# A change to a kernel

A Trainium2 kernel in Tile for eight cores. Each change is traced through the code before it is run; then its result is given, and at the end why.

## The inputs

From the reference program:

~~~python
D_MODEL = 1024
BATCH = 1
SEQ = 512
DEPTH = 1
N_BRANCH = 4
MIX_WIDTH = D_MODEL // N_BRANCH
EPS = 1e-6
Q_BLOCK = 128
A_HEAD_DIM = 64
A_HEADS = MIX_WIDTH // A_HEAD_DIM
IDX_HEADS = 8
IDX_DIM = 32
TOPK_MAX = 256
POOL_WINDOWS = (2, 4, 8, 16)
POOL_GROUPS = len(POOL_WINDOWS)
POOL_GROUP_DIM = MIX_WIDTH // POOL_GROUPS
GMLP_CHUNK = 128
GMLP_GROUPS = 4
GMLP_GROUP_DIM = MIX_WIDTH // GMLP_GROUPS
SB_HEAD_DIM = 64
SB_HEADS = MIX_WIDTH // SB_HEAD_DIM
D_FF = ((8 * D_MODEL + 3 * 256 - 1) // (3 * 256)) * 256
SPLIT_SIZES = (
    MIX_WIDTH, MIX_WIDTH, MIX_WIDTH,
    IDX_HEADS * IDX_DIM,
    IDX_DIM,
    IDX_HEADS,
    MIX_WIDTH,
    MIX_WIDTH, MIX_WIDTH,
    MIX_WIDTH, MIX_WIDTH, MIX_WIDTH,
    N_BRANCH * D_MODEL,
)
D_IN = sum(SPLIT_SIZES)
kernel_name = "hybrid_gated_dsa_pool_gmlp_stickbreak"
_drawn_inputs = setup_float32
def setup_float32(seed: int = 0) -> dict:
    key = jax.random.key(0)
    ks = jax.random.split(key, 17)
    f32 = jnp.float32
    def nrm(k, shape, s):
        return jax.random.normal(k, shape, f32) * s
    return {
        "x": nrm(ks[0], (BATCH, SEQ, D_MODEL), 1.0),
        "mix_norm": 1.0 + nrm(ks[1], (DEPTH, D_MODEL), 0.05),
        "w_in": nrm(ks[2], (DEPTH, D_MODEL, D_IN), D_MODEL ** -0.5),
        "attn_q_norm": 1.0 + nrm(ks[3], (DEPTH, A_HEAD_DIM), 0.05),
        "attn_k_norm": 1.0 + nrm(ks[4], (DEPTH, A_HEAD_DIM), 0.05),
        "pool_w": nrm(ks[5], (DEPTH, POOL_GROUPS, POOL_GROUP_DIM, POOL_GROUP_DIM), POOL_GROUP_DIM ** -0.5),
        "pool_scale": 1.0 + nrm(ks[6], (DEPTH, MIX_WIDTH), 0.05),
        "gmlp_norm": 1.0 + nrm(ks[7], (DEPTH, MIX_WIDTH), 0.05),
        "gmlp_w_s": nrm(ks[8], (DEPTH, GMLP_GROUPS, GMLP_CHUNK, GMLP_CHUNK), GMLP_CHUNK ** -0.5),
        "gmlp_b": 1.0 + nrm(ks[9], (DEPTH, GMLP_GROUPS, GMLP_CHUNK), 0.1),
        "w_branch": nrm(ks[10], (DEPTH, N_BRANCH, MIX_WIDTH, D_MODEL), MIX_WIDTH ** -0.5),
        "w_out": nrm(ks[11], (DEPTH, D_MODEL, D_MODEL), D_MODEL ** -0.5),
        "ffn_norm": 1.0 + nrm(ks[12], (DEPTH, D_MODEL), 0.05),
        "w_ffn_gate": nrm(ks[13], (DEPTH, D_MODEL, D_FF), D_MODEL ** -0.5),
        "w_ffn_up": nrm(ks[14], (DEPTH, D_MODEL, D_FF), D_MODEL ** -0.5),
        "w_ffn_down": nrm(ks[15], (DEPTH, D_FF, D_MODEL), D_FF ** -0.5),
    }
def setup_float32(seed=0):
    import zlib
    import numpy as np
    out = dict(_drawn_inputs(seed))
    spreads = {}
    factors = {'attn_q_norm': 8.0,
     'attn_k_norm': 8.0,
     'gmlp_norm': 5.109,
     'pool_scale': 3.996,
     'gmlp_b': 2.821,
     'ffn_norm': 3.755}
    for name, (base, spread) in spreads.items():
        noise = np.random.default_rng([zlib.crc32(name.encode()), seed]).standard_normal(out[name].shape)
        drawn = base * np.exp(spread * noise) if base else spread * noise
        out[name] = __import__('jax').numpy.asarray(drawn.astype(out[name].dtype))
    for name, factor in factors.items():
        out[name] = (out[name] * factor).astype(out[name].dtype)
    return out
def setup_inputs():
    return {k: jnp.asarray(v).astype(jnp.bfloat16) for k, v in setup_float32(0).items()}
~~~

## The kernel

This version passes the check below.

~~~python
import ml_dtypes
import numpy as np
import concourse.bass as bass
from concourse import mybir
BF = mybir.dt.bfloat16
F32 = mybir.dt.float32
AF = mybir.ActivationFunctionType
ALU = mybir.AluOpType
AX = mybir.AxisListType
G8 = [list(range(8))]
S, D = 512, 1024
BIG = 1e30
EPS = 1e-6
def input_shard_spec():
    c8 = ("core_a", "core_b", "hbm")
    return {
        "x": (None, c8, None),
        "w_ffn_gate": (None, None, c8),
        "w_ffn_up": (None, None, c8),
        "w_ffn_down": (None, c8, None),
    }
def _consts():
    eye = np.eye(128, dtype=np.float32)
    i64 = np.eye(64, dtype=np.float32)
    s = np.arange(128)
    parts = {}
    parts["neg_ge"] = -(s[:, None] >= s[None, :]).astype(np.float32)
    parts["le"] = (s[:, None] <= s[None, :]).astype(np.float32)
    sel = np.zeros((128, 2, 32), np.float32)
    for r in range(8):
        for i in range(16):
            for c in range(2):
                sel[16 * r + i, c, 16 * c + i] = 1.0
    parts["sel"] = sel.reshape(128, 64)
    off, o = {}, 0
    for k, v in parts.items():
        off[k] = (o, v.shape[1])
        o += v.shape[1]
    cb = np.concatenate(list(parts.values()), axis=1).astype(ml_dtypes.bfloat16)
    stk = np.block([[i64, i64], [i64, i64]]).astype(np.float32)
    fold = np.tile(np.eye(32), (4, 1))
    cf = np.concatenate([stk, fold], axis=1).astype(np.float32)
    poolm = np.zeros((8, 128, 3, 128), np.float32)
    for r in range(8):
        w = (2, 4, 8, 16)[r // 2]
        d = s[None, :] - s[:, None]
        inw = ((d >= 0) & (d < w)).astype(np.float32)
        poolm[r, :, 0] = inw / np.minimum(s + 1, w)[None, :] - eye
        poolm[r, :, 1] = inw / w - eye
        d2 = d + 128
        poolm[r, :, 2] = (d2 < w).astype(np.float32) / w
    poolm = poolm.reshape(8, 128, 384)
    bias = np.zeros((8, 128, 256), np.float64)
    sp = np.arange(512)
    for r in range(8):
        t = 64 * r + np.arange(64)
        order = -(2.0 ** (-100.0 + sp // 128)) * (1.0 + (sp % 128) / 128.0)
        full = np.where(sp[None, :] > t[:, None], -BIG * (1.0 + sp[None, :] // 4 / 128.0), order[None, :])
        bias[r, :64] = full[:, :256]
        bias[r, 64:] = full[:, 256:]
    return cb, off, cf, poolm.astype(ml_dtypes.bfloat16), bias.astype(ml_dtypes.bfloat16)
def kernel(tc, ins, outs):
    nc = tc.nc
    cb_np, coff, cf_np, poolm_np, bias_np = _consts()
    cb_d = nc.inline_tensor(cb_np, name="kc_bf")
    cf_d = nc.inline_tensor(cf_np, name="kc_f32")
    poolm_d = nc.inline_tensor(poolm_np, name="kc_pool")
    ident_d = nc.inline_tensor(np.eye(128, dtype=np.float32).astype(ml_dtypes.bfloat16), name="kc_id")
    bias_d = nc.inline_tensor(bias_np, name="kc_bias")
    x_d = ins["x"][0]
    win = ins["w_in"][0]
    wbr = ins["w_branch"][0]
    tpid = nc.tensor.partition_id()
    todd = nc.tensor.snap(tpid % 2)
    gpid = nc.gpsimd.partition_id()
    gpair = nc.gpsimd.snap(gpid // 2)
    godd = nc.gpsimd.snap(gpid % 2)
    ghalf = nc.gpsimd.snap(gpid // 4)
    vpid = nc.vector.partition_id()
    vodd = nc.vector.snap(vpid % 2)
    from contextlib import ExitStack
    with ExitStack() as es:
        cst = es.enter_context(tc.sbuf_pool(name="cst", bufs=1))
        wk = es.enter_context(tc.sbuf_pool(name="wk", bufs=1))
        tmp = es.enter_context(tc.sbuf_pool(name="tmp", bufs=2))
        psp = es.enter_context(tc.psum_pool(name="psp", bufs=6))
        psl = es.enter_context(tc.psum_pool(name="psl", bufs=1))
        es.enter_context(tc.manual_schedule())
        def T(shape, dt, name, pool=wk, tag=None):
            return pool.tile(shape, dt, name=name, tag=tag or name)
        def P(shape, dt=F32):
            return psp.tile(shape, dt, name="bank")
        def PL(shape, tag, dt=F32):
            return psl.tile(shape, dt, name=tag, tag=tag)
        def dma(out, in_, q=None):
            (q or nc.sync).dma_start(out=out, in_=in_)
        gate_t = T([1, 32], BF, "gate_t")
        ngate = [0]
        def gate(ap):
            i = ngate[0]
            ngate[0] += 1
            dma(gate_t[0:1, i : i + 1], ap)
        class Xchg:
            def __init__(self, shared, n):
                self.cm = tc.collective(replica_groups=G8, shared_outs=shared, sems=n)
                self.cc = self.cm.__enter__()
                self.i = 0
            def send(self, out, in_, **kw):
                sem = self.cc.sems[self.i]
                self.i += 1
                inc = self.cc.remote_dma_broadcast_einops(out, in_, remote_sem=sem, **kw)
                self.cc.wait_inc(sem, inc, acquire=[out])
            def send_all(self, pairs, **kw):
                sem = self.cc.sems[self.i]
                self.i += 1
                inc = sum(self.cc.remote_dma_broadcast_einops(o, i, remote_sem=sem, **kw) for o, i in pairs)
                self.cc.wait_inc(sem, inc, acquire=[o for o, _ in pairs])
            def close(self):
                self.cm.__exit__(None, None, None)
        def tables(name):
            nc.scalar.preload_act_table_set(name)
        def act(out, in_, f, **kw):
            nc.scalar.activation(out, in_, f, **kw)
        mm = nc.tensor.matmul
        V = nc.vector
        NLE = "natural_log_exp_and_others"
        def w_cols(c0, n):
            return win[:, c0 : c0 + n].rearrange("(k p) c -> p k c", p=128)
        def w_dyn(c0, n):
            return win[:, bass.ds(c0, n)].rearrange("(k p) c -> p k c", p=128)
        x_own = T([64, D], BF, "x_own")
        dma(x_own[:], x_d)
        ident = T([128, 128], BF, "ident", cst)
        dma(ident[:], ident_d[:, :], nc.scalar)
        gm8 = T([8, 128], BF, "gm8")
        dma(gm8[:], ins["mix_norm"][0].rearrange("(k p) -> k p", p=128))
        cf = T([128, 160], F32, "cf", cst)
        dma(cf[:], cf_d[:, :], nc.scalar)
        w_idx = T([128, 8, 296], BF, "w_idx", tag="W1")
        dma(w_idx[:, :, 256:296], w_cols(1024, 40))
        dma(w_idx[:, :, 0:256], w_cols(768, 256))
        tables(NLE)
        pid = nc.sync.partition_id()
        pair = nc.sync.snap(pid // 2)
        odd = nc.sync.snap(pid % 2)
        wDqk = T([128, 8, 2, 64], BF, "wDqk")
        dma(wDqk[:, :, 0, :], w_dyn(1832 + pair * 64, 64))
        dma(wDqk[:, :, 1, :], w_dyn(2088 + pair * 64, 64))
        bias_t = T([128, 256], BF, "bias_t")
        dma(bias_t[:], bias_d[bass.ds(pid, 1), :, :].rearrange("o p c -> (o p) c"))
        wVP = T([128, 8, 128], BF, "wVP")
        dma(wVP[:, :, 0:32], w_dyn(2344 + pid * 32, 32))
        poolm = T([128, 3, 128], BF, "poolm")
        dma(poolm[:], poolm_d[bass.ds(pid, 1), :, :].rearrange("o p (a c) -> (o p) a c", a=3))
        cb = T([128, cb_np.shape[1]], BF, "cb", cst)
        made = {}
        def C(k, rows=128):
            if k in made:
                return made[k][0:rows, :]
            o, n = coff[k]
            return cb[0:rows, o : o + n]
        G = nc.gpsimd
        prm = T([16, 128], BF, "prm")
        G.memset(prm[:], 0.0)
        mhalf = T([128, 16], F32, "mhalf", cst)
        G.memset(mhalf[:], -0.5)
        dma(prm[0:8, :], ins["ffn_norm"][0].rearrange("(k p) -> k p", p=128), G)
        for h in range(2):
            dma(prm[8:9, 64 * h : 64 * h + 64], ins[("attn_k_norm", "attn_q_norm")[h]][0].unsqueeze(0), G)
        srt = T([128, 130], F32, "srt")
        swp = T([128, 130], F32, "swp")
        mn = T([128, 130], F32, "mn")
        G.memset(srt[:, 0:1], 3e38)
        G.memset(swp[:, 0:1], 3e38)
        G.memset(mn[:, 129:130], -0.1 * BIG)
        for nme in ("neg_one", "blk64", "stk_neg0", "stk_neg1"):
            made[nme] = T([128, 128], BF, nme, cst)
        G.memset(made["neg_one"][:], -1.0)
        G.memset(made["blk64"][:], 0.0)
        for h in range(2):
            hs_ = slice(64 * h, 64 * h + 64)
            G.memset(made["blk64"][hs_, hs_], 1.0)
            G.memset(made[f"stk_neg{h}"][:], 0.0)
        wsrc = T([128, S], BF, "wsrc", cst)
        V.memset(wsrc[:], 0.0)
        epst = T([128, 1], F32, "epst", cst)
        V.memset(epst[:], EPS)
        eK = T([128, 8, 2, 64], BF, "eK")
        hT = T([128, 8, 8, 64], BF, "hT", tag="hT")
        eKA = T([128, 8, 256], BF, "eKA")
        eV = T([128, 4, 8, 32], BF, "eV")
        eBD = T([128, 4, S], BF, "eBD")
        eC = T([128, 8, 128], BF, "eC")
        eMB = [T([128, 8, 32], BF, f"eMB{h}") for h in range(2)]
        eMG = [T([128, 8, 32], BF, f"eMG{h}") for h in range(2)]
        eQ = T([128, 8, 64], BF, "eQ")
        eH = [T([128, 8, 2, 4, 32], BF, f"eH{h}") for h in range(2)]
        eR = [T([128, 8, 2, 16], F32, f"eR{h}") for h in range(2)]
        rT = [T([128, 2], F32, f"rT{h}") for h in range(2)]
        eYa = T([128, 4, D], BF, "eYa")
        eO0 = T([128, 8, 256], BF, "eO0")
        eO = T([64, 8, 512], BF, "eO")
        X1 = Xchg(
            [
                eK[:], hT[:], eKA[:], eQ[:], eV[:], eBD[:], eC[:], eMB[0][:], eMB[1][:], eMG[0][:], eMG[1][:],
                eH[0][:], eH[1][:], eR[0][:], eR[1][:], rT[0][:], rT[1][:], eYa[:], eO0[:], eO[:],
            ],
            29,
        )
        X2 = X3 = X1
        def warm(cnt, n=S, dyn=False):
            dm = PL([128, S], "L1")
            for i in range(cnt):
                mm(dm[:, 0:n], lhsT=wsrc[:, 0:128], rhs=wsrc[:, 0:n], start=True, stop=True)
                if dyn and i == 4:
                    mm(dm[:, 0:4], lhsT=wsrc[:, 0:128], rhs=wsrc[:, bass.ds(todd * 4, 4)], start=True, stop=True)
        warm(6, dyn=True)
        dma(prm[11:12, 0:32], ins["pool_scale"][0][bass.ds(pid * 32, 32)].unsqueeze(0))
        dma(prm[9:10, :], ins["gmlp_norm"][0][bass.ds(odd * 128, 128)].unsqueeze(0))
        junk = T([128, D], BF, "junk")
        sso = T([64, 1], F32, "sso")
        act(junk[0:64, :], x_own[:], AF.Square, accum_out=sso[:])
        pgm = P([128, 8], BF)
        nc.tensor.transpose(pgm[:], gm8[:], ident[0:8, 0:8])
        gmx = T([128, 8], F32, "gmx")
        V.tensor_copy(gmx[:], pgm[:])
        ptx = P([128, 8, 64], BF)
        for k in range(8):
            nc.tensor.transpose(ptx[:, k, :], x_own[:, 128 * k : 128 * k + 128], ident[0:64, 0:64])
        xf = T([128, 8, 64], F32, "xf")
        xh = T([128, 8, 64], BF, "xh")
        xl = T([128, 8, 64], BF, "xl")
        hs = [slice(4 * h, 4 * h + 4) for h in range(2)]
        warm(3, 256)
        for sl in hs:
            V.tensor_tensor(xf[:, sl], ptx[:, sl], gmx[:, sl].unsqueeze(2).to_broadcast([128, 4, 64]), ALU.mult)
        prs_ = P([128, 65])
        mm(prs_[:, 0:64], lhsT=sso[:].to_broadcast([64, 128]), rhs=cf[0:64, 0:64], start=True, stop=True)
        mm(prs_[:, 64:65], lhsT=cf[0:64, 0:128], rhs=sso[:], start=True, stop=True)
        act(xh[:, hs[0]], xf[:, hs[0]], AF.Copy)
        act(xh[:, hs[1]], xf[:, hs[1]], AF.Copy)
        rb = T([128, 65], F32, "rb")
        act(rb[:], prs_[:], AF.Ln, scale=1.0 / D, bias=epst[:])
        act(rb[:], rb[:], AF.Exp, scale=-0.5)
        for sl in hs:
            V.tensor_tensor(xl[:, sl], xf[:, sl], xh[:, sl], ALU.subtract)
        hn = T([128, 8, 64], BF, "hn")
        G.tensor_tensor(hn[:], xf[:], rb[:, 0:64].unsqueeze(1).to_broadcast([128, 8, 64]), ALU.mult)
        pkI = P([128, 64])
        n = 0
        for xx in (xh, xl):
            for k in range(8):
                for q in range(4):
                    mm(
                        pkI[32 * q : 32 * q + 32, :], lhsT=w_idx[:, k, 256:288], rhs=xx[:, k, :], start=n == 0,
                        stop=n == 15, tile_position=(0, 32 * q), skip_group_check=True,
                    )
                n += 1
        kf = T([128, 64], F32, "kf")
        V.tensor_tensor(kf[:], pkI[:], rb[:, 0:64], ALU.mult)
        kI = T([128, 2, 64], BF, "kI")
        V.tensor_tensor(kI[:, 0, :], pkI[:], rb[:, 0:64], ALU.mult)
        V.tensor_tensor(kI[:, 1, :], kf[:], kI[:, 0, :], ALU.subtract)
        X1.send(eK[:], kI[:], repeat="R p a f -> S p R a f")
        X1.send(hT[:], hn[:], repeat="R p k t -> S p R k t")
        for h in range(2):
            hs_ = slice(64 * h, 64 * h + 64)
            for c in range(2):
                G.tensor_scalar(
                    made[f"stk_neg{h}"][hs_, 64 * c : 64 * c + 64], ident[hs_, hs_], -BIG, None, ALU.mult
                )
        gate(kI[0:1, 1, 0:1])
        wkq = T([128, 8, 128], BF, "wkq")
        dma(wkq[:, :, 0:64], w_dyn(256 + pair * 64, 64))
        dma(wkq[:, :, 64:128], w_dyn(pair * 64, 64))
        dma(wVP[:, :, 32:96], w_dyn(1064 + pair * 64, 64))
        dma(wVP[:, :, 96:128], w_dyn(512 + pid * 32, 32))
        dma(cb[:], cb_d[:, :])
        wgv = T([128, 8, 256], BF, "wgv")
        dma(wgv[:], w_cols(1576, 256))
        wgu = T([128, 8, 128], BF, "wgu")
        dma(wgu[:], w_dyn(1320 + odd * 128, 128))
        wgrp = T([64, 32], BF, "wgrp")
        dma(wgrp[:], ins["pool_w"][0][bass.ds(pair, 1), :, bass.ds(odd * 32, 32)].rearrange("o c d -> (o c) d"))
        ws = T([128, 2, 128], BF, "ws")
        dma(ws[:], ins["gmlp_w_s"][0][bass.ds(odd * 2, 2)].rearrange("g (t j) s -> (g t) j s", j=2))
        bsm = T([1, 2, 128], BF, "bsm")
        dma(bsm[:], ins["gmlp_b"][0][bass.ds(odd * 2, 2), :].unsqueeze(0))
        wg = T([128, 8, 4, 128], BF, "wg")
        def load_wg(n):
            dma(wg[:, :, n, :], w_dyn(2600 + n * 1024 + pid * 128, 128))
        load_wg(1)
        wbBD = T([128, 4, 128], BF, "wbBD")
        for b in range(2):
            for h in range(2):
                dma(
                    wbBD[:, 2 * b + h, :],
                    wbr[1 + 2 * b].rearrange("(r h i) d -> r h i d", h=2, i=16)[:, h, :, bass.ds(pid * 128, 128)],
                )
        wbC = T([128, 2, 128], BF, "wbC")
        xo = T([128, 2, 256], BF, "xo")
        wbA = T([128, 2, D], BF, "wbA")
        wo = T([128, 8, D], BF, "wo")
        wor = ins["w_out"][0].rearrange("(k p) d -> p k d", p=128)
        def load_wo(b):
            dma(wo[:, 2 * b : 2 * b + 2], wor[:, 2 * b : 2 * b + 2])
        wGU = T([128, 8, 704], BF, "wGU")
        wdn = T([128, 3, D], BF, "wdn", tag="wdn")
        pq = P([128, 2, 64])
        for c in range(2):
            n = 0
            for xx in (xh, xl):
                for k in range(8):
                    mm(
                        pq[:, c, :], lhsT=w_idx[:, k, c * 128 : c * 128 + 128], rhs=xx[:, k, :],
                        start=n == 0, stop=n == 15,
                    )
                    n += 1
        qIh = T([128, 2, 64], BF, "qIh")
        qf = T([128, 2, 64], F32, "qf")
        V.tensor_tensor(qf[:], pq[:], rb[:, 0:64].unsqueeze(1).to_broadcast([128, 2, 64]), ALU.mult)
        act(qIh[:], qf[:], AF.Copy)
        qIl = T([128, 2, 64], BF, "qIl")
        V.tensor_tensor(qIl[:], qf[:], qIh[:], ALU.subtract)
        pw = P([128, 8])
        for hh in range(2):
            n = 0
            for xx in (xh, xl):
                for k in range(8):
                    mm(
                        pw[64 * hh : 64 * hh + 64, :], lhsT=xx[:, k, :], rhs=w_idx[:, k, 288:296],
                        start=n == 0, stop=n == 15,
                    )
                    n += 1
        wsc = T([128, 4], F32, "wsc")
        for hh in range(2):
            sl = slice(64 * hh, 64 * hh + 64)
            V.tensor_scalar(wsc[sl, :], pw[sl, hh::2], rb[sl, 64:65], None, ALU.mult)
        sdg = T([128, 4, 64], F32, "sdg")
        V.tensor_tensor(
            sdg[:], cf[:, 0:64].unsqueeze(1).to_broadcast([128, 4, 64]),
            wsc[:].unsqueeze(2).to_broadcast([128, 4, 64]), ALU.mult,
        )
        psco = PL([128, 256], "L0")
        rls = []
        def head_sum(n, w_, rl):
            for hf in range(2):
                mm(
                    psco[64 * hf : 64 * hf + 64, :], lhsT=w_, rhs=rl[:, 256 * hf : 256 * hf + 256],
                    start=n == 0, stop=n == 2, skip_group_check=True,
                )
        for j in range(4):
            pz = P([128, S])
            for n, (qa, b) in enumerate(((qIh, 0), (qIl, 0), (qIh, 1))):
                for hh in range(2):
                    c, g = (2 * j + hh) // 4, (2 * j + hh) % 4
                    mm(
                        pz[64 * hh : 64 * hh + 64, :],
                        lhsT=qa[32 * g : 32 * g + 32, c, :],
                        rhs=eK[32 * g : 32 * g + 32, :, b, :],
                        start=n == 0,
                        stop=n == 2,
                    )
            rl = T([128, S], F32, f"rl{j}")
            if j % 2 == 0:
                act(rl[:], pz[:], AF.Relu)
            elif j == 1:
                V.tensor_scalar(rl[:], pz[:], 0.0, None, ALU.max)
            else:
                V.tensor_scalar(rl[:], pz[:], 0.0, wsc[:, 3:4], ALU.max, ALU.mult)
            rls.append(rl)
        rl23 = T([128, S], F32, "rl23")
        V.scalar_tensor_tensor(rl23[:], rls[2][:], wsc[:, 2:3], rls[3][:], ALU.mult, ALU.add)
        head_sum(0, sdg[:, 0, :], rls[0])
        head_sum(1, sdg[:, 1, :], rls[1])
        pqD = P([128, S])
        def qk_mm(ks):
            for k in ks:
                mm(
                    pqD[:], lhsT=wDqk[:, k].rearrange("p a b -> p (a b)"), rhs=hT[:, :, k, :], start=k == 0,
                    stop=k == 7,
                )
        qk_mm(range(0, 2))
        head_sum(2, cf[:, 0:64], rl23)
        sc0 = T([128, 256], F32, "sc0")
        V.tensor_tensor(sc0[:], psco[:], bias_t[:], ALU.add)
        qk_mm(range(2, 8))
        qD = T([64, S], BF, "qD")
        act(qD[:], pqD[0:64, :], AF.Copy, scale=0.125)
        kD = T([64, S], BF, "kD")
        act(kD[:], pqD[64:128, :], AF.Copy)
        pprm = P([128, 16], BF)
        nc.tensor.transpose(pprm[:], prm[:], ident[0:16, 0:16])
        prf = T([128, 16], F32, "prf")
        act(prf[:], pprm[:], AF.Copy)
        gff, psc, bmg = prf[:, 0:8], prf[0:32, 11:12], prf[:, 9:10]
        gkq = T([128, 1], F32, "gkq")
        G.tensor_copy(gkq[0:64, :], prf[0:64, 8:9])
        G.tensor_scalar(gkq[64:128, :], prf[64:128, 8:9], 0.125, None, ALU.mult)
        scw = T([128, 256], F32, "scw")
        rnd = [0]
        def topk(cnt):
            for _ in range(cnt):
                r = rnd[0]
                rnd[0] += 1
                cur = sc0 if r == 0 else scw
                V.max(out=srt[:, 8 * r + 1 : 8 * r + 9], in_=cur[:])
                if r < 15:
                    V.match_replace(
                        out=scw[:], in_to_replace=srt[:, 8 * r + 1 : 8 * r + 9], in_values=cur[:], imm_value=-3e38
                    )
        pkq = PL([128, 256], "L1")
        for k in range(8):
            mm(
                pkq[:].rearrange("p (r t) -> p r t", r=4), lhsT=wkq[:, k, :],
                rhs=hT[:, bass.ds(todd * 4, 4), k, :], start=k == 0, stop=k == 7,
            )
        sqa = T([128, 256], BF, "sqa")
        act(sqa[:], pkq[:], AF.Square)
        kqg = T([128, 256], F32, "kqg", tag="sdg")
        act(kqg[:], pkq[:], AF.Copy, scale=gkq[:])
        pvp = P([128, 4, 128])
        def v_pool(c):
            for k in range(8):
                for j in range(2):
                    mm(
                        pvp[64 * j : 64 * j + 64, c, :], lhsT=hT[:, 2 * c + j, k, :], rhs=wVP[:, k, :],
                        start=k == 0, stop=k == 7,
                    )
        v_pool(0)
        v_pool(1)
        pss = P([128, 256])
        mm(pss[:], lhsT=C("blk64"), rhs=sqa[:], start=True, stop=True)
        v_pool(2)
        v_pool(3)
        lna = T([128, 256], F32, "lna")
        act(lna[:], pss[:], AF.Ln, scale=1.0 / 64, bias=epst[:])
        act(lna[:], lna[:], AF.Exp, scale=-0.5)
        topk(5)
        hTc = T([128, 8, 128], BF, "hTc")
        G.tensor_copy(hTc[:].rearrange("p k (r t) -> p r k t", r=2), hT[:, bass.ds(gpair * 2, 2), :, :])
        kq = T([128, 2, 256], BF, "kq")
        G.tensor_tensor(kq[:, 0, :], kqg[:], lna[:], ALU.mult)
        tables("softplus")
        vD = T([128, 4, 32], BF, "vD")
        act(vD[:], pvp[:, :, 0:32], AF.Copy)
        vA = T([128, 4, 32], BF, "vA")
        act(vA[:], pvp[:, :, 96:128], AF.Copy)
        pin = T([128, 4, 64], BF, "pin")
        act(pin[:], pvp[:, :, 32:96], AF.Copy)
        X2.send(eKA[0:64], kq[0:64, 0, :], repeat="R p f -> S p R f")
        X2.send(eV[:], vA[:], repeat="R p c d -> S p c R d")
        G.tensor_copy(kq[64:128, 1, :], kq[64:128, 0, :])
        X2.send(
            eQ[0:64], kq[64:128].rearrange("p a (r t) -> p (a r) t", r=4), rearrange="R p S f -> S p R f"
        )
        gate(kq[0:1, 0, 255:256])
        load_wg(3)
        load_wg(2)
        dma(wbC[:], wbr[2].rearrange("(c p) d -> p c d", p=128)[:, :, bass.ds(pid * 128, 128)])
        load_wg(0)
        dma(wbA[:], wbr[0].rearrange("(c p) d -> p c d", p=128))
        dma(wo[:, 0], wor[:, 0])
        def causal(ap):
            G.affine_select(
                out=ap, in_=ap, pattern=[[1, 128]], compare_op=ALU.is_ge, fill=0.0, base=-1, channel_multiplier=-1
            )
        pzs, sps = [], []
        for i in range(4):
            t0 = 128 * i
            pz = P([128, S])
            mm(pz[:, t0:], lhsT=kD[:, t0 : t0 + 128], rhs=qD[:, t0:], start=True, stop=False, skip_group_check=True)
            sp_ = T([128, S], BF, f"spD{i}")
            act(sp_[:, t0:], pz[:, t0:], AF.Softplus)
            causal(sp_[:, t0 : t0 + 128])
            pzs.append(pz)
            sps.append(sp_)
        tg = {}
        def gate_mm(n, ks=range(8), pg=None):
            pg = pg or P([128, S])
            for k in ks:
                mm(pg[:], lhsT=wg[:, k, n, :], rhs=hT[:, :, k, :], start=k == 0, stop=k == 7)
            return pg
        def gate_act(n, pg):
            tg[n] = T([128, S], F32, f"tg{n}", tag=f"rl{n}")
            act(tg[n][:], pg[:], AF.Tanh, scale=0.5)
        tables("gelu_apprx_tanh_and_others")
        pgvu = PL([128, 512], "L0")
        pgv, pgu = pgvu[:, 0:256], pgvu[:, 256:384]
        for k in range(8):
            mm(pgv, lhsT=hTc[:, k, :], rhs=wgv[:, k, :], start=k == 0, stop=k == 7)
        for k in range(8):
            mm(pgu, lhsT=wgu[:, k, :], rhs=hTc[:, k, :], start=k == 0, stop=k == 7)
        for g in range(2):
            mm(
                pgvu[64 * g : 64 * g + 64, 384:512], lhsT=made["neg_one"][0:1, 0:64], rhs=bsm[:, g, :], start=True,
                stop=True, skip_group_check=True,
            )
        gv = T([128, 256], F32, "gv")
        gsum = T([128, 2], F32, "gsum")
        act(gv[:], pgv, AF.Gelu_apprx_tanh, accum_out=gsum[:, 0:1])
        nmean = T([128, 1], F32, "nmean")
        uT = T([128, 128], F32, "uT")
        act(uT[:], pgu, AF.Gelu_apprx_tanh)
        bb = T([128, 128], BF, "bb")
        act(bb[:], pgvu[:, 384:512], AF.Copy, scale=-1.0)
        tables("exp_and_others")
        pws = PL([128, 2, 128], "L1", BF)
        for j in range(2):
            nc.tensor.transpose(pws[:, j, :], ws[:, j, :], ident[:])
        pg1 = gate_mm(1, range(0, 2))
        aD = []
        for i in range(4):
            t0 = 128 * i
            pz = pzs[i]
            mm(pz[:, t0:], lhsT=C("neg_ge"), rhs=sps[i][:, t0:], start=False, stop=i == 3, skip_group_check=True)
            for j in range(i + 1, 4):
                mm(
                    pz[:, 128 * j :], lhsT=C("neg_one"), rhs=sps[j][:, 128 * j :], start=False, stop=j == 3,
                    skip_group_check=True,
                )
            a_ = T([128, S], BF, f"aD{i}")
            act(a_[:, t0:], pz[:, t0:], AF.Exp)
            aD.append(a_)
        topk(5)
        wsT = T([128, 2, 128], BF, "wsT")
        V.tensor_tensor(
            wsT[:].rearrange("p g (t j) -> p g j t", j=2), pws[:].rearrange("p j (g t) -> p g j t", g=2),
            C("le").rearrange("p (t j) -> p j t", j=2).unsqueeze(1).to_broadcast([128, 2, 2, 64]), ALU.mult,
        )
        G.tensor_scalar(nmean[:], gsum[:, 0:1], -1.0 / 256, None, ALU.mult)
        qA = T([64, 4, 64], BF, "qA")
        G.tensor_copy(
            qA[:].unsqueeze(2),
            eQ[0:64].rearrange("p (h b) t -> p h b t", b=2)[:, :, bass.ds(ghalf, 1), :],
        )
        for i in range(4):
            causal(aD[i][:, 128 * i : 128 * i + 128])
        topk(5)
        gate_mm(1, range(2, 8), pg1)
        ppl = P([64, S])
        for c in range(4):
            t0 = 128 * c
            mm(ppl[:, t0 : t0 + 128], lhsT=pin[:, c, :], rhs=poolm[:, min(c, 1), :], start=True, stop=c == 0)
            if c:
                mm(ppl[:, t0 : t0 + 128], lhsT=pin[:, c - 1, :], rhs=poolm[:, 2, :], start=False, stop=True)
        pld = T([64, S], BF, "pld")
        act(pld[:], ppl[:], AF.Copy)
        act(junk[:, 0:256], gv[:], AF.Square, bias=nmean[:], accum_out=gsum[:, 1:2])
        lnr = T([128, 1], F32, "lnr")
        G.tensor_scalar(lnr[:], gsum[:, 1:2], 1.0 / 256, EPS, ALU.mult, ALU.add)
        G.tensor_tensor(lnr[:], lnr[:], mhalf[:, 0:1], ALU.pow)
        vn = T([128, 128], BF, "vn")
        G.tensor_scalar(vn[:], gv[:, bass.ds(godd * 128, 128)], nmean[:], lnr[:], ALU.add, ALU.mult)
        pls = []
        for c in range(2):
            pl = PL([128, S], f"L{c}")
            for hh in range(2):
                h = 2 * c + hh
                mm(
                    pl[64 * hh : 64 * hh + 64, :], lhsT=qA[:, h, :],
                    rhs=eKA[0:64, 2 * h : 2 * h + 2, :].rearrange("p r t -> p (r t)"),
                    start=True, stop=False, skip_group_check=True,
                )
            pls.append(pl)
        po = P([32, S])
        for i in range(4):
            t0 = 128 * i
            mm(po[:, t0:], lhsT=vD[:, i, :], rhs=aD[i][:, t0:], start=i == 0, stop=i == 3, skip_group_check=True)
        oBD = T([64, S], BF, "oBD")
        act(oBD[32:64, :], po[:], AF.Copy)
        py = P([32, S])
        mm(py[:], lhsT=wgrp[:], rhs=pld[:], start=True, stop=True)
        act(oBD[0:32, :], py[:], AF.Copy, scale=psc)
        X2.send_all(
            [(eBD[:, i, :], oBD[16 * i : 16 * i + 16, :]) for i in range(4)], repeat="R p f -> S (R p) f"
        )
        gate(oBD[0:1, 511:512])
        dma(wo[:, 1], wor[:, 1])
        for hh in range(2):
            act(swp[64 * hh : 64 * hh + 64, 1:121], srt[64 - 64 * hh : 128 - 64 * hh, 1:121], AF.Copy)
        gate_act(1, pg1)
        gate_act(3, gate_mm(3))
        pmx = P([128, 128])
        for g in range(2):
            mm(
                pmx[64 * g : 64 * g + 64, :], lhsT=vn[:, 64 * g : 64 * g + 64], rhs=wsT[:, g, :], start=True,
                stop=True,
            )
        topk(1)
        for hh in range(2):
            V.tensor_copy(swp[64 * hh : 64 * hh + 64, 121:129], srt[64 - 64 * hh : 128 - 64 * hh, 121:129])
        V.tensor_tensor(mn[:, 0:129], srt[:, 0:129], swp[:, 128::-1], ALU.min)
        thr = T([128, 1], F32, "thr")
        V.reduce_max(thr[:], mn[:], axis=AX.X)
        nm = T([128, 256], BF, "nm")
        V.tensor_scalar(nm[:], sc0[:], thr[:], None, ALU.is_lt)
        for c in range(2):
            for hf in range(2):
                mm(
                    pls[c][:, 256 * hf : 256 * hf + 256], lhsT=C(f"stk_neg{hf}"), rhs=nm[:],
                    start=False, stop=True, skip_group_check=True,
                )
        oC = T([128, 128], BF, "oC")
        oC32 = T([128, 128], F32, "oC32")
        V.scalar_tensor_tensor(oC32[:], pmx[:], bmg, bb[:], ALU.mult, ALU.add)
        V.tensor_tensor(oC[:], oC32[:], uT[:], ALU.mult)
        X2.send(eC[:], oC[:], repeat="R p f -> S p R f")
        gate(nm[0:1, 0:1])
        load_wo(1)
        nmx = T([128, 2], F32, "nmx")
        den = T([128, 2], F32, "den")
        prs, dgs = [], []
        for c in range(2):
            V.tensor_reduce(nmx[:, c : c + 1], pls[c][:], axis=AX.X, op=ALU.max, negate=True)
        tg2 = T([128, 2, 8, 32], F32, "tg2", tag="rl2")
        def half_gate(n, th, ks=range(8), pg=None):
            pg = pg or P([128, 8, 32])
            for k in ks:
                mm(pg[:], lhsT=wg[:, k, n, :], rhs=hT[:, :, k, 32 * th : 32 * th + 32], start=k == 0, stop=k == 7)
            return pg
        pg2 = half_gate(2, 0)
        for c in range(2):
            pr_ = T([128, S], BF, f"pr{c}")
            act(pr_[:], pls[c][:], AF.Exp, bias=nmx[:, c : c + 1], accum_out=den[:, c : c + 1])
            prs.append(pr_)
            if c == 0:
                gate(pr_[0:1, 0:1])
                load_wo(2)
                dma(wo[:, 6], wor[:, 6])
        mgs = T([128, 3, S], BF, "mgs", tag="W1")
        def half(ap, th):
            return ap.rearrange("p (a h b) -> p a h b", a=8, h=2)[:, :, th]
        def merge(i, n, pr):
            V.scalar_tensor_tensor(mgs[:, i, :], tg[n][:], 1.0, pr[:], ALU.add, ALU.mult)
        act(tg2[:, 0], pg2[:], AF.Tanh, scale=0.5)
        pB = P([128, S])
        pD = P([128, S])
        for pr, o in ((pB, 0), (pD, 2)):
            for i in range(2):
                mm(pr[:], lhsT=wbBD[:, o + i, :], rhs=eBD[:, o + i, :], start=i == 0, stop=i == 1)
        for c in range(2):
            rden = T([128, 1], F32, f"rden{c}")
            V.reciprocal(rden[:], den[:, c : c + 1])
            dg = T([128, 128], BF, f"dg{c}")
            V.tensor_scalar(dg[:], ident[:], rden[:], None, ALU.mult)
            dgs.append(dg)
        merge(0, 1, pB)
        merge(1, 3, pD)
        mg3 = T([128, S], BF, "mg3", tag="rl23")
        V.tensor_tensor(mg3[:], mgs[:, 0, :], mgs[:, 1, :], ALU.add)
        pC = P([128, S])
        for b in range(2):
            mm(pC[:], lhsT=wbC[:, b, :], rhs=eC[:, b::2, :], start=b == 0, stop=b == 1)
        wusrc = ins["w_ffn_up"][0].rearrange("(k p) f -> p k f", p=128)
        wgsrc = ins["w_ffn_gate"][0].rearrange("(k p) f -> p k f", p=128)
        xos = x_d.rearrange("(h t) (q f) -> h q t f", h=2, q=4)
        def merge_half(th):
            m2 = T([128, 8, 32], BF, f"m2{th}")
            V.scalar_tensor_tensor(m2[:], tg2[:, th], 1.0, half(pC[:], th), ALU.add, ALU.mult)
            mB = T([128, 8, 32], BF, f"mB{th}")
            V.tensor_tensor(mB[:], half(mg3[:], th), m2[:], ALU.add)
            if th == 0:
                gate(mg3[0:1, 511:512])
                dma(wo[:, 7], wor[:, 7])
                dma(wGU[:, :, 352:384], wusrc[:, :, 320:352])
                dma(xo[:, 0, :], xos[0])
                dma(xo[:, 1, :], xos[1])
            return mB
        pT = T([128, 2, 4, 128], BF, "pT", tag="rl0")
        for c in range(2):
            ppT = P([128, 4, 128])
            for i in range(4):
                mm(ppT[:, i, :], lhsT=prs[c][:, 128 * i : 128 * i + 128], rhs=dgs[c][:], start=True, stop=True)
            act(pT[:, c], ppT[:], AF.Copy)
        pg00 = half_gate(0, 0)
        mGs = [T([128, 8, 32], BF, f"mG{h}") for h in range(2)]
        act(mGs[0][:], pg00[:], AF.Tanh, scale=0.5)
        mB0 = merge_half(0)
        X2.send(eMB[0][:], mB0[:], rearrange="R p S f -> S p R f")
        X2.send(eMG[0][:], mGs[0][:], rearrange="R p S f -> S p R f")
        poA = P([128, 2, 64])
        for c in range(2):
            for i in range(4):
                for hh in range(2):
                    mm(
                        poA[64 * hh : 64 * hh + 64, c, :],
                        lhsT=eV[:, i, 4 * c + 2 * hh : 4 * c + 2 * hh + 2, :].rearrange("p r d -> p (r d)"),
                        rhs=pT[:, c, i, 64 * hh : 64 * hh + 64], start=i == 0, stop=i == 3, skip_group_check=True,
                    )
        oA = T([128, 2, 64], BF, "oA")
        V.tensor_copy(oA[:], poA[:])
        pg2 = half_gate(2, 1)
        act(tg2[:, 1], pg2[:], AF.Tanh, scale=0.5)
        pA = [P([128, 8, 32]) for _ in range(2)]
        def proj_a(th):
            for m in range(8):
                for c in range(2):
                    mm(
                        pA[th][:, m, :], lhsT=wbA[:, c, 128 * m : 128 * m + 128],
                        rhs=oA[:, c, 32 * th : 32 * th + 32], start=c == 0, stop=c == 1,
                    )
        proj_a(0)
        px = [PL([128, 256], f"L{h}") for h in range(2)]
        def w_out(th, src, first, last, ks=range(8)):
            for k in ks:
                for q in range(4):
                    mm(
                        px[th][32 * q : 32 * q + 32, :], lhsT=src[:, k, :], rhs=wo[:, k, 256 * q : 256 * q + 256],
                        start=first and k == 0, stop=last and k == 7, skip_group_check=True,
                        tile_position=(0, 32 * q),
                    )
        mA0s = [T([128, 8, 32], BF, f"mA0{th}") for th in range(2)]
        def mix_mult(th):
            V.scalar_tensor_tensor(mA0s[th][:], eMG[th][:], 1.0, pA[th][:], ALU.add, ALU.mult)
        def mix_add(th):
            mA = T([128, 8, 32], BF, f"mA{th}")
            V.tensor_tensor(mA[:], mA0s[th][:], eMB[th][:], ALU.add)
            return mA
        mix_mult(0)
        gate(mA0s[0][0:1, 7, 31:32])
        dma(wGU[:, 0::2, 0:352], wgsrc[:, 0::2])
        dma(wGU[:, 0:4:2, 384:704], wusrc[:, 0:4:2, 0:320])
        mA = mix_add(0)
        pg01 = half_gate(0, 1)
        act(mGs[1][:], pg01[:], AF.Tanh, scale=0.5)
        tables(NLE)
        mB1 = merge_half(1)
        X3.send(eMB[1][:], mB1[:], rearrange="R p S f -> S p R f")
        X3.send(eMG[1][:], mGs[1][:], rearrange="R p S f -> S p R f")
        x2b = T([128, 2, 256], BF, "x2b")
        h2T = [T([128, 2, 4, 32], BF, f"h2T{h}") for h in range(2)]
        x2 = T([128, 2, 256], F32, "x2")
        x2l = T([128, 256], BF, "x2l")
        ss2 = T([128, 2], F32, "ss2")
        gfv = gff.rearrange("p (q c) -> p c q", c=2).unsqueeze(3)
        def residual(th, between=None):
            for c in range(2):
                csl = slice(128 * c, 128 * c + 128)
                V.scalar_tensor_tensor(x2b[:, th, csl], px[th][:, csl], 0.5, xo[:, th, csl], ALU.mult, ALU.add)
            if th == 0:
                mix_mult(1)
                gate(x2b[0:1, 0, 0:1])
                dma(wGU[:, 1::2, 0:352], wgsrc[:, 1::2])
            act(junk[:, 0:256], x2b[:, th, :], AF.Square, accum_out=ss2[:, th : th + 1])
            for c in range(2):
                ph = P([128, 4, 32], BF)
                nc.tensor.transpose(
                    ph[:].rearrange("p a t -> p (a t)"), x2b[:, th, c * 128 : c * 128 + 128], ident[:]
                )
                V.tensor_tensor(h2T[th][:, c], ph[:], gfv[:, c].to_broadcast([128, 4, 32]), ALU.mult)
                X3.send(eH[th][:, :, c], h2T[th][:, c], repeat="R p k t -> S p R k t")
                if c == 0 and between:
                    between()
        def x2_full(th):
            V.scalar_tensor_tensor(x2[:, th, :], px[th][:], 0.5, xo[:, th, :], ALU.mult, ALU.add)
        def norm_stats(th):
            pst = P([128, 34])
            mm(
                pst[:, 0:32], lhsT=ss2[:, th : th + 1].to_broadcast([128, 128]), rhs=cf[:, 128:160], start=True,
                stop=True,
            )
            for c2 in range(2):
                mm(
                    pst[0:16, 32 + c2 : 33 + c2], lhsT=cf[:, 128 + 16 * c2 : 144 + 16 * c2],
                    rhs=ss2[:, th : th + 1], start=True, stop=True,
                )
            rs2 = T([128, 2, 16], F32, f"rs2{th}")
            rsf = rs2[:].rearrange("p c i -> p (c i)")
            rsc = T([16, 2], F32, f"rsc{th}")
            act(rsf, pst[:, 0:32], AF.Ln, scale=1.0 / D, bias=epst[:])
            act(rsc[:], pst[0:16, 32:34], AF.Ln, scale=1.0 / D, bias=epst[0:16])
            act(rsf, rsf, AF.Exp, scale=-0.5)
            act(rsc[:], rsc[:], AF.Exp, scale=-0.5)
            X3.send(eR[th][:], rs2[:], repeat="R p c i -> S p R c i")
            X3.send(rT[th][:], rsc[:], repeat="R p c -> S (R p) c")
        w_out(0, mA, True, True)
        proj_a(1)
        mixed = []
        residual(0, lambda: mixed.append(mix_add(1)))
        norm_stats(0)
        x2_full(0)
        gate(h2T[0][0:1, 1, 3, 31:32])
        for k0 in (4, 1):
            dma(wGU[:, k0::2, 384:704], wusrc[:, k0::2, 0:320])
        FN = (128, 128, 96)
        hid = T([128, 3, 4, 128], BF, "hid")
        ypa = T([128, 4, D], BF, "ypa")
        o_, _ = coff["sel"]
        def ffn_mm(col, c0, n, halves=(0, 1), pp=None):
            th, cs = c0 // 2, slice(16 * (c0 % 2), 16 * (c0 % 2) + 16 * n)
            pp = pp or P([128, n * 128])
            for c in halves:
                for q in range(4):
                    mm(
                        pp[:], lhsT=wGU[:, 2 * q + c, col : col + 128], rhs=eH[th][:, :, c, q, cs],
                        start=c == 0 and q == 0, stop=c == 1 and q == 3,
                    )
            return pp
        def ffn_mm64(c0, n):
            th, cs = c0 // 2, slice(16 * (c0 % 2), 16 * (c0 % 2) + 16 * n)
            pp = P([128, n * 64])
            for c in range(2):
                for q in range(4):
                    for b in range(2):
                        mm(
                            pp[64 * b : 64 * b + 64, :], lhsT=wGU[:, 2 * q + c, 640:704],
                            rhs=eH[th][:, 4 * b : 4 * b + 4, c, q, cs],
                            start=c == 0 and q == 0, stop=c == 1 and q == 3, skip_group_check=True,
                        )
            return pp
        def qv(ap, n, j=8):
            return ap.rearrange("p (j c i) -> p c j i", c=n, j=j)
        def ffn_act(pg, c0, n, f):
            fn = FN[f]
            rv = eR[c0 // 2][0:fn, :, c0 % 2 : c0 % 2 + n, :].rearrange("p j c i -> p c j i")
            t1 = tmp.tile([128, n, 8, 16], F32, name="t1")
            V.tensor_tensor(t1[0:fn], qv(pg[0:fn, :], n), rv, ALU.mult)
            s1 = tmp.tile([128, n, 8, 16], F32, name=f"s1{f}")
            act(s1[0:fn], t1[0:fn], AF.Silu)
            return s1
        def ffn_up(s1, pg, c0, n, f):
            hv = hid[:, f, c0 : c0 + n, :].rearrange("p c (j i) -> p c j i", j=8)
            if f < 2:
                pu = ffn_mm(384 + 128 * f, c0, n)
                V.tensor_tensor(hv, s1[:], qv(pu[:], n), ALU.mult)
            else:
                pu = ffn_mm64(c0, n)
                V.tensor_tensor(hv[64:96], s1[64:96], qv(pg[96:128, :], n), ALU.mult)
                for b in range(2):
                    js = slice(4 * b, 4 * b + 4)
                    V.tensor_tensor(
                        hv[0:64, :, js, :], s1[0:64, :, js, :], qv(pu[64 * b : 64 * b + 64, :], n, 4), ALU.mult
                    )
        def gate_up(c0, n, f):
            pg = ffn_mm(128 * f, c0, n)
            ffn_up(ffn_act(pg, c0, n, f), pg, c0, n, f)
        def down_mm(pd, c, h, fs):
            for f in fs:
                fn = FN[f]
                mm(
                    pd[:], lhsT=hid[0:fn, f, c, :], rhs=wdn[0:fn, f, 512 * h : 512 * h + 512],
                    start=f == 0, stop=f == 2,
                )
        def evac(eng, c, pd, h, lo, hi):
            o = ypa[:, c, 512 * h + lo : 512 * h + hi]
            if eng == 0:
                V.tensor_scalar(o, pd[:, lo:hi], rT[c // 2][:, c % 2 : c % 2 + 1], None, ALU.mult)
            else:
                act(o, pd[:, lo:hi], AF.Copy, scale=rT[c // 2][:, c % 2 : c % 2 + 1])
        def down(c):
            pds = [P([128, 512]) for _ in range(2)]
            for h in range(2):
                down_mm(pds[h], c, h, range(3))
                evac(h, c, pds[h], h, 0, 512)
            X3.send(eYa[:, c, :], ypa[:, c, :], rearrange="R (S i) f -> S (R i) f")
        def sel(c):
            return cb[:, o_ + 32 * (c % 2) : o_ + 32 * (c % 2) + 32]
        def reduce_first():
            rp = PL([128, 256], "L0")
            for c in range(2):
                for q in range(4):
                    mm(
                        rp[32 * q : 32 * q + 32, :], lhsT=sel(c), rhs=eYa[:, c, 256 * q : 256 * q + 256],
                        start=c == 0, stop=c == 1, tile_position=(0, 32 * q), skip_group_check=True,
                    )
            fo = T([128, 256], BF, "fo0")
            V.tensor_tensor(fo[:], rp[:], x2[:, 0, :], ALU.add)
            X3.send(eO0[:], fo[:], repeat="R p f -> S p R f")
            for q in range(4):
                dma(
                    outs[0][0][:, 256 * q : 256 * q + 256].rearrange("(r h t) f -> h t r f", h=2, t=32)[0],
                    eO0[32 * q : 32 * q + 32],
                )
        def sel_mm(dst, c, dh, hf, start):
            mm(
                dst, lhsT=sel(c), rhs=eYa[:, c, 512 * dh + 256 * hf : 512 * dh + 256 * hf + 256], start=start,
                stop=True, tile_position=(0, 32 * dh), skip_group_check=True,
            )
        def rows_of(c, dh):
            return slice(32 * dh + 16 * (c % 2), 32 * dh + 16 * (c % 2) + 16)
        def send_rows(c, fo, dhs):
            X3.send_all([(eO[rows_of(c, dh)], fo[rows_of(c, dh)]) for dh in dhs], repeat="R p f -> S p R f")
        def store_rows(c, dhs, q=None):
            for dh in dhs:
                dma(
                    outs[0][0][:, 512 * dh : 512 * dh + 512].rearrange("(r c i) f -> c i r f", c=4, i=16)[c],
                    eO[rows_of(c, dh), :, :], q,
                )
        def reduce_third():
            rp = PL([64, 512], "L0")
            for hf in range(2):
                for dh in range(2):
                    sel_mm(rp[32 * dh : 32 * dh + 32, 256 * hf : 256 * hf + 256], 2, dh, hf, True)
            fo = T([64, 512], BF, "fo2")
            V.tensor_tensor(fo[:], rp[:], x2d[:], ALU.add)
            send_rows(2, fo, (0, 1))
        def reduce_last():
            fo = T([64, 512], BF, "fo3")
            rps = [[P([64, 256]), P([64, 256])], [P([64, 256]), P([64, 256])]]
            for dh in range(2):
                for hf in range(2):
                    q = 2 * dh + hf
                    for i, xx in enumerate((x2b[:, 1, :], x2l[:])):
                        mm(
                            rps[dh][hf][32 * dh : 32 * dh + 32, :], lhsT=ident[:, 32 * q : 32 * q + 32], rhs=xx,
                            start=i == 0, stop=False, tile_position=(0, 32 * dh), skip_group_check=True,
                        )
            for dh in range(2):
                sl = slice(32 * dh, 32 * dh + 32)
                for hf in range(2):
                    sel_mm(rps[dh][hf][sl, :], 3, dh, hf, False)
                V.tensor_copy(fo[sl, 0:256], rps[dh][0][sl, :])
                act(fo[sl, 256:512], rps[dh][1][sl, :], AF.Copy)
                send_rows(3, fo, (dh,))
            store_rows(2, (0, 1))
            store_rows(3, (0,), nc.scalar)
            store_rows(3, (1,))
        w_out(1, mixed[0], True, True)
        pgs = [ffn_mm(128 * f, 0, 2, (0,)) for f in (0, 1)]
        residual(1)
        gate(h2T[1][0:1, 1, 3, 31:32])
        dma(wdn[:, 0:2, :], ins["w_ffn_down"][0][0:256].rearrange("(c p) d -> p c d", p=128))
        dma(wdn[0:96, 2, :], ins["w_ffn_down"][0][256:352])
        pgs.append(ffn_mm(256, 0, 2, (0,)))
        norm_stats(1)
        tables("silu_and_others")
        x2_full(1)
        G.tensor_tensor(x2l[:], x2[:, 1, :], x2b[:, 1, :], ALU.subtract)
        x2d = T([64, 512], F32, "x2d", tag="xf")
        for q in range(4):
            G.tensor_copy(
                x2d[32 * (q // 2) : 32 * (q // 2) + 32, 256 * (q % 2) : 256 * (q % 2) + 256],
                x2[32 * q : 32 * q + 32, 1, :],
            )
        s1s = [ffn_act(ffn_mm(128 * f, 0, 2, (1,), pgs[f]), 0, 2, f) for f in range(3)]
        for f in range(3):
            ffn_up(s1s[f], pgs[f], 0, 2, f)
        gate_up(2, 1, 0)
        down(0)
        down(1)
        gate_up(2, 1, 1)
        gate_up(2, 1, 2)
        pgx = ffn_mm(256, 3, 1)
        reduce_first()
        ffn_up(ffn_act(pgx, 3, 1, 2), pgx, 3, 1, 2)
        down(2)
        gate_up(3, 1, 0)
        gate_up(3, 1, 1)
        pds = [P([128, 256]) for _ in range(4)]
        def down3(fs):
            for j in range(4):
                for f in fs:
                    fn = FN[f]
                    mm(
                        pds[j][:], lhsT=hid[0:fn, f, 3, :], rhs=wdn[0:fn, f, 256 * j : 256 * j + 256],
                        start=f == 2, stop=f == 1,
                    )
        down3((2, 0))
        down3((1,))
        for j in range(4):
            o = ypa[:, 3, 256 * j : 256 * j + 256]
            if j % 2 == 0:
                V.tensor_scalar(o, pds[j][:], rT[1][:, 1:2], None, ALU.mult)
            else:
                act(o, pds[j][:], AF.Copy, scale=rT[1][:, 1:2])
                hsl = slice(256 * j - 256, 256 * j + 256)
                X3.send(eYa[:, 3, hsl], ypa[:, 3, hsl], rearrange="R (S i) f -> S (R i) f")
        reduce_third()
        reduce_last()
        X3.close()
~~~

## The check

Each version is built for the chip and then run in the instruction-level simulator with its race detector on. The run must end, and the outputs must be finite and agree with the reference within bounds. A version can fail by a data race, a semaphore race, a deadlock, NaN or inf, wrong values, a read of memory that it has not written, or a refusal by the build. The simulator fills memory that was never written with NaN and refuses most reads of bytes that still belong to an earlier tile. Tile gives a tile its slot at its first write; tiles of one tag take their slots in the order in which the code first writes them, while other ready work may be reordered; a deadlock over slots is found when the kernel is built.

## Change 1, to the kernel above

~~~diff
--- before.py
+++ after.py
@@ -205,7 +205,7 @@
                 eK[:], hT[:], eKA[:], eQ[:], eV[:], eBD[:], eC[:], eMB[0][:], eMB[1][:], eMG[0][:], eMG[1][:],
                 eH[0][:], eH[1][:], eR[0][:], eR[1][:], rT[0][:], rT[1][:], eYa[:], eO0[:], eO[:],
             ],
-            29,
+            28,
         )
         X2 = X3 = X1
         def warm(cnt, n=S, dyn=False):
@@ -485,29 +485,30 @@
             tg[n] = T([128, S], F32, f"tg{n}", tag=f"rl{n}")
             act(tg[n][:], pg[:], AF.Tanh, scale=0.5)
         tables("gelu_apprx_tanh_and_others")
-        pgvu = PL([128, 512], "L0")
+        pgvu = PL([128, 384], "L0")
         pgv, pgu = pgvu[:, 0:256], pgvu[:, 256:384]
         for k in range(8):
             mm(pgv, lhsT=hTc[:, k, :], rhs=wgv[:, k, :], start=k == 0, stop=k == 7)
         for k in range(8):
             mm(pgu, lhsT=wgu[:, k, :], rhs=hTc[:, k, :], start=k == 0, stop=k == 7)
-        for g in range(2):
-            mm(
-                pgvu[64 * g : 64 * g + 64, 384:512], lhsT=made["neg_one"][0:1, 0:64], rhs=bsm[:, g, :], start=True,
-                stop=True, skip_group_check=True,
-            )
         gv = T([128, 256], F32, "gv")
+        pws = PL([128, 2, 128], "L1", BF)
+        for j in range(2):
+            nc.tensor.transpose(pws[:, j, :], ws[:, j, :], ident[:])
         gsum = T([128, 2], F32, "gsum")
         act(gv[:], pgv, AF.Gelu_apprx_tanh, accum_out=gsum[:, 0:1])
         nmean = T([128, 1], F32, "nmean")
         uT = T([128, 128], F32, "uT")
         act(uT[:], pgu, AF.Gelu_apprx_tanh)
-        bb = T([128, 128], BF, "bb")
-        act(bb[:], pgvu[:, 384:512], AF.Copy, scale=-1.0)
+        wsT = T([128, 2, 128], BF, "wsT")
+        act(
+            wsT[:].rearrange("p g (t j) -> p g j t", j=2), pws[:].rearrange("p j (g t) -> p g j t", g=2), AF.Copy
+        )
+        G.affine_select(
+            out=wsT[:], in_=wsT[:], pattern=[[0, 2], [1, 128]], compare_op=ALU.is_ge, fill=0.0, base=0,
+            channel_multiplier=-1,
+        )
         tables("exp_and_others")
-        pws = PL([128, 2, 128], "L1", BF)
-        for j in range(2):
-            nc.tensor.transpose(pws[:, j, :], ws[:, j, :], ident[:])
         pg1 = gate_mm(1, range(0, 2))
         aD = []
         for i in range(4):
@@ -523,11 +524,6 @@
             act(a_[:, t0:], pz[:, t0:], AF.Exp)
             aD.append(a_)
         topk(5)
-        wsT = T([128, 2, 128], BF, "wsT")
-        V.tensor_tensor(
-            wsT[:].rearrange("p g (t j) -> p g j t", j=2), pws[:].rearrange("p j (g t) -> p g j t", g=2),
-            C("le").rearrange("p (t j) -> p j t", j=2).unsqueeze(1).to_broadcast([128, 2, 2, 64]), ALU.mult,
-        )
         G.tensor_scalar(nmean[:], gsum[:, 0:1], -1.0 / 256, None, ALU.mult)
         qA = T([64, 4, 64], BF, "qA")
         G.tensor_copy(
@@ -581,6 +577,12 @@
             act(swp[64 * hh : 64 * hh + 64, 1:121], srt[64 - 64 * hh : 128 - 64 * hh, 1:121], AF.Copy)
         gate_act(1, pg1)
         gate_act(3, gate_mm(3))
+        pbb = P([128, 128])
+        for g in range(2):
+            mm(
+                pbb[64 * g : 64 * g + 64, :], lhsT=made["neg_one"][0:1, 0:64], rhs=bsm[:, g, :], start=True,
+                stop=True,
+            )
         pmx = P([128, 128])
         for g in range(2):
             mm(
@@ -603,7 +605,7 @@
                 )
         oC = T([128, 128], BF, "oC")
         oC32 = T([128, 128], F32, "oC32")
-        V.scalar_tensor_tensor(oC32[:], pmx[:], bmg, bb[:], ALU.mult, ALU.add)
+        V.scalar_tensor_tensor(oC32[:], pmx[:], bmg, pbb[:], ALU.mult, ALU.subtract)
         V.tensor_tensor(oC[:], oC32[:], uT[:], ALU.mult)
         X2.send(eC[:], oC[:], repeat="R p f -> S p R f")
         gate(nm[0:1, 0:1])
~~~

### Trace

1. The diff, hunk by hunk.
   - `Xchg(..., 29)` becomes 28 semaphores.
   - `pgvu` (psl, tag L0) shrinks from 512 to 384 columns, and its two bias matmuls go.
   - The `pws` transposes (psl, tag L1, BF) move ahead of the Gelu activations.
   - `bb` is removed. `wsT` is now written by a ScalarE Copy from `pws`, then masked in place by a GpSimd `affine_select`.
   - The VectorE `wsT` multiply by `C("le")` is removed.
   - `pbb`, a new psp bank [128, 128] F32, takes the bias matmuls just before `pmx`.
   - The `oC32` instruction now reads `pbb[:]` and uses `ALU.subtract`.

2. Are 28 semaphores enough? `send` and `send_all` each take one index.
   - eK, hT: 2. eKA, eV, eQ: 5. The eBD `send_all`: 6. eC: 7. eMB and eMG for half 0: 9. For half 1: 11.
   - `residual` sends two eH parts per half: 15. `norm_stats` sends eR and rT per half: 19.
   - `down(0)`, `down(1)`, `down(2)`: 22. `reduce_first`: 23. The `ypa` column 3 loop sends at j=1 and j=3: 25.
   - `reduce_third`: 26. `reduce_last` sends once per dh: 28.
   - The last index is `self.cc.sems[27]`. A list of 28 holds it, and the old 29 had one spare that no send took.

3. Does anything still use the removed columns of `pgvu`? `pgv` is 0:256 and `pgu` is 256:384, so both lie within 384. The only reader of 384:512 was the `bb` activation, which is gone. 384 × 4 = 1536 bytes stays inside one 2 KiB bank.

4. Is L1 free for the earlier `pws`? The previous L1 tile is `pkq`, read by `act(sqa...)` and `act(kqg...)`, both far earlier on ScalarE. The transposes need those two reads and the loaded `ws` and `ident`; none of these waits on `pws`. The next L1 tile is `pls[1]`, whose first matmul must wait for the `wsT` Copy. That Copy precedes the Exp loop on ScalarE and depends only on the transposes. No cycle arises.

5. Is the new `wsT` chain correct? `ws` has partition 64g+t and free (j, s), so `pws[s, j, 64g+t]` is the weight for row 2t+j of group g.
   - The Copy sends that to `wsT` at `g (t j)`, the same destination view as before. Its views are [128, 2, 2, 64] on both sides. Reading bf16 from PSUM on ScalarE is allowed, and the output is in SBUF.
   - The select value is 0·g + 1·t − p. `is_ge` keeps t ≥ p. For p=0 all 128 columns stay; for p=64 columns 64 to 127 stay; for p=127 only column 127 stays. That equals `le`, which is s ≤ t.
   - Its operand is `wsT` in SBUF, so GpSimd touches no PSUM. Tile tracks the Copy, the select and the later `pmx` matmul through the tile `wsT`, which replaces the ordering the removed VectorE multiply gave.

6. Neighbours: the two Copies and the Gelus sit between `tables("gelu_apprx_tanh_and_others")` and `tables("exp_and_others")`. The Trainium skill's ScalarE page lists copy among the filler functions in every set, so no table is missing. The GpSimd select precedes `nmean`, which only needs `gsum[:, 0:1]`; neither waits on the other.

7. Can `pbb` block the psp ring of 6? Around it the order is `pg1`, `ppl`, `po`, `py`, the bank of `gate_mm(3)`, `pbb`, `pmx`, then `pg2`, `pB`, `pD`.
   - `pbb` takes a sixth bank and `pmx` reuses one whose reader has an earlier place.
   - `pbb` and `pmx` are held until the `oC32` instruction, which follows the last `topk(1)` and the threshold on VectorE. The PE work ahead of that point is already printed before `pg2`. `pg2`, `pB` and `pD` can reuse banks read by ScalarE earlier, such as those of `po`, `py` and `pg1`. No slot waits on a later instruction.

8. Is `pbb` written fully and in time? g=0 writes partitions 0 to 63 and g=1 writes 64 to 127, 128 columns each, both with `start=True`. The quadrants differ, so the clears do not interact. `made["neg_one"][0:1, 0:64]` is [1, 64] and `bsm[:, g, :]` is [1, 128]; the product is −b on every row. The read needs these matmuls, and Tile supplies that wait.

9. Is the arithmetic of `oC32` the same on paper? Before, `bb` = −(−b) = b and the result was pmx·bmg + b. Now pmx·bmg − (−b) is the same sum. The algebra closes; the rounding of b also disappears.

10. Is the operand set legal for VectorE? The line is `V.scalar_tensor_tensor(oC32[:], pmx[:], bmg, pbb[:], ALU.mult, ALU.subtract)`.
    - `pmx = P([128, 128])` is a psp tile, hence PSUM. `pbb = P([128, 128])` is also PSUM. `bmg` is `prf[:, 9:10]`, an SBUF pointer scalar, which does not count as a tensor input.
    - The Trainium skill's PSUM page allows at most one PSUM tensor input to a VectorE instruction; given two, the chip reads the second as zeros and reports no error. The exceptions are pointer scalars and the match-value pairs, and this instruction is neither.
    - Elsewhere the kernel keeps to the rule: `merge` pairs SBUF `tg` with PSUM `pr`, and the residual pairs PSUM `px` with SBUF `xo`. The old line paired PSUM `pmx` with SBUF `bb`. Thus the removal of `bb` makes this the only VectorE instruction with two PSUM tensors.

11. What follows from that? No branch avoids the line: it is emitted once on every core. If the rule is enforced when the instruction is built, the kernel is refused. If it got as far as running with the chip's semantics, `pbb` would read as zeros, the `gmlp_b` term (about 2.8 after its factor of 2.821) would vanish from `oC32`, and eC would be finite but wrong. The printed lines do not show which check meets it.

12. Weighing. Semaphores, L0, L1, the mask, the bank ring and the bias algebra close. The one fault is certain on every schedule: two PSUM tensor inputs to one VectorE instruction. This operand combination is likely met first at the build, so a refusal is the leading forecast, with wrong values behind it should the build let the instruction through.

Verdict before the run: the build refuses it (chance of passing: 10 in 100).

### Result

The version was refused by the build.

~~~text
AssertionError: scalar_tensor_tensor: in0 and in1 cannot both be in PSUM; an instruction reads at most one non-scalar input from PSUM (copy one to SBUF first)
~~~

## Trying a fix

Step 10 found it: `in0` is `pmx[:]`, `in1` is `pbb[:]`, both psp tiles in PSUM. One must reach SBUF first. Copying `pbb` on ScalarE suits: its matmuls come before `pmx`, and −b fits BF exactly. No other printed VectorE line pairs two PSUM tensors.

~~~diff
--- before.py
+++ after.py
@@ -584,4 +584,6 @@
                 stop=True,
             )
+        bb = T([128, 128], BF, "bb")
+        act(bb[:], pbb[:], AF.Copy)
         pmx = P([128, 128])
         for g in range(2):
@@ -606,5 +608,5 @@
         oC = T([128, 128], BF, "oC")
         oC32 = T([128, 128], F32, "oC32")
-        V.scalar_tensor_tensor(oC32[:], pmx[:], bmg, pbb[:], ALU.mult, ALU.subtract)
+        V.scalar_tensor_tensor(oC32[:], pmx[:], bmg, bb[:], ALU.mult, ALU.subtract)
         V.tensor_tensor(oC[:], oC32[:], uT[:], ALU.mult)
         X2.send(eC[:], oC[:], repeat="R p f -> S p R f")
~~~

The instruction now reads one PSUM tensor, `pmx`, and `bb` from SBUF, so the assertion no longer applies; pmx·bmg − (−b) is the intended sum. `bb` takes the 256 bytes per partition it had in the original kernel, and `pbb` is released before the threshold. Copy needs no new table set. What remains is a fault behind the refusal, such as the moved `pws`, the in-place select or a slot wait. None was found, so passing is likely. Chance of passing: 88 in 100.

The patched version passed the check.

The run confirms that one PSUM tensor input is accepted and that 28 semaphores, the early `pws` and the in-place select pass together; no hunk was tested alone, and nothing ran on a chip. The patch cures the fault, giving up only the direct read of `pbb`. "`pbb` is released before the threshold" is too strong: nothing orders the ScalarE copy against it. Copying `pmx` instead would also serve.

## Why change 1 failed

The deciding rule is that a VectorE instruction reads at most one non-scalar input from PSUM. It comes from the build's assertion, and the Trainium skill's PSUM page states the same limit. Before the change, the SBUF tile `bb` protected the `oC32` line: the bias left its bank through ScalarE, so `pmx` was the one PSUM tensor.

On a chip. The build refuses this version, so no program exists and nothing reaches a chip.

The trace in hindsight. The forecast was right, and by the true cause: step 10 decided it.

Two side remarks are false. Step 6 says "the two Copies" sit between the table loads; in the failing version only the `wsT` Copy stands there, because the one into `bb` was removed. Step 9 says "the rounding of b also disappears"; nothing was rounded, since `bsm` is bf16, multiplying by −1 is exact, and `bb` is bf16 as well.

Step 2's count of 28 sends is right on recounting. The patched version keeps 28 semaphores, the early `pws`, the `affine_select` and `pbb` as a psp bank, so the pass settles those doubts for the check. Step 7's ring ran only with `pbb` read by the ScalarE copy; its case of `pbb` held until the `oC32` instruction was not run. Step 11 left open which check would meet the fault; the build did. Its wrong-values branch is a consequence of the same line, absent from the patched version.

To carry over. When a change removes an SBUF copy of a PSUM result and feeds the bank straight to a two-tensor VectorE instruction, check which pool the other tensor input comes from: at most one may be in PSUM, and a per-partition scalar does not count.
